# A change to a kernel

A Trainium2 kernel in raw Bass. Each change is traced through the code before it is run; then its result is given, and at the end why.

## The inputs

From the reference program:

~~~python
D_MODEL = 1024
BATCH = 1
SEQ = 256
DEPTH = 1
CHUNK = 64
EPS = 1e-6
GLA_HEADS = 4
GLA_DK = 128
GLA_DV = 128
GLA_LOWRANK = 16
GLA_TAU = 16.0
GLA_QK = GLA_HEADS * GLA_DK
GLA_V = GLA_HEADS * GLA_DV
SGU_GROUPS = 4
SGU_GROUP_DIM = 128
SGU_BLOCK = 128
SGU_W = SGU_GROUPS * SGU_GROUP_DIM
PEER_HEADS = 8
PEER_DKEY = 256
PEER_NKEYS = 128
PEER_TOPK = 16
PEER_EXPERTS = PEER_NKEYS * PEER_NKEYS
PEER_TOKEN_BLOCK = 128
IN_COLS = (GLA_QK, GLA_QK, GLA_V, GLA_V, GLA_LOWRANK, SGU_W, SGU_W, D_MODEL, D_MODEL)
IN_WIDTH = sum(IN_COLS)
ATTN_HEADS = 8
ATTN_QK_DIM = 32
ATTN_V_DIM = 2 * ATTN_QK_DIM
ATTN_WIDTH = ATTN_HEADS * ATTN_V_DIM
Q_BLOCK = 128
SSM_HEADS = 16
SSM_HEAD_DIM = 64
SSM_WIDTH = SSM_HEADS * SSM_HEAD_DIM
SSM_GROUPS = 2
SSM_HEADS_PER_GROUP = SSM_HEADS // SSM_GROUPS
SSM_STATE = 128
CONV_WIDTH = 4
CHUNK_2 = 128
MIX_WIDTH = ATTN_WIDTH + SSM_WIDTH
D_FF = 2816
Q_COLS = ATTN_HEADS * 2 * ATTN_QK_DIM
K_COLS = ATTN_HEADS * 2 * ATTN_QK_DIM
def setup_inputs(seed=0):
    out = dict(first_inputs(seed))
    for name, value in second_inputs(seed + 1).items():
        if name != "x":
            out[name + "_2"] = value
    return out
def setup_inputs(seed=0):
    import zlib
    import numpy as np
    out = dict(_drawn_inputs(seed))
    spreads = {}
    factors = {'gla_norm_g': 7.925,
     'sgu_ln_g': 11.824,
     'sgu_ln_b': 11.82,
     'sgu_b': 8.311,
     'lambda_q1_2': 8.0,
     'lambda_k1_2': 6.248,
     'lambda_k2_2': 45.925,
     'attn_subln_g_2': 3.068,
     'conv_b_2': 3.429,
     'ffn2_post_g_2': 3.571,
     'norm2_g': 2.829}
    for name, (base, spread) in spreads.items():
        noise = np.random.default_rng([zlib.crc32(name.encode()), seed]).standard_normal(out[name].shape)
        drawn = base * np.exp(spread * noise) if base else spread * noise
        out[name] = __import__('jax').numpy.asarray(drawn.astype(out[name].dtype))
    for name, factor in factors.items():
        out[name] = (out[name] * factor).astype(out[name].dtype)
    return out
~~~

## The kernel

This version passes the check below. Parts that the changes do not touch are left out, as marked.

~~~python
import math
from contextlib import ExitStack
import concourse.bass as bass
from concourse import mybir
P = 128
T, D = 256, 1024
NT, NK = T // P, D // P
RING = 3
PART = 1024
ITEM = 2 * PART
NBUF = 3
EPS = 1e-6
GLA_H, GLA_TAU, CH = 4, 16.0, 64
# ... lines 14 to 20 stand in the diff
AT_H, AT_D, AT_V = 8, 32, 64
LAMBDA_INIT = 0.8 - 0.6 * math.exp(0.0)
SSM_H, SSM_G, SSM_P = 16, 2, 64
XC = 12
# ... lines 25 to 30 left out
EXP0 = WQ0 + 2 * 4
FFA0 = EXP0 + P
FFI = 3 * NF // 2
MIX0 = FFA0 + FFI
RAW2 = MIX0 + 2 * 8
# ... lines 36 to 41 stand in the diff
S_END = S_FFB + 3 * NF
COLS = {}
_at = 0
for _name, _n in (("norm1", 8), ("norm2", 8), ("gla", 4), ("ffa", 8), ("mix", 8), ("ffb", 8), ("subln", 1),
                  ("ssm", 8), ("convw", XC * CONVW), ("convb", XC), ("sgub", 4)):
    COLS[_name] = (_at, _n)
    _at += _n
# ... lines 49 to 51 left out
_parts, _counted = 0, 0
def _part(main=None, other=None):
    global _parts, _counted
    if main is None and other is None:
        _counted += 1
        PART_END[_parts] = ("part_used", _counted)
    else:
        PART_END[_parts] = other or ("main", main)
    _parts += 1
def _use(*names_who):
    for name, who in names_who:
        USE_PART[name] = _parts - 1
        MAIN.append((name, who))
def _by_feature(a, b, wa, wb):
    _part(), _part(main=a), _use((a, wa)), _part(), _part(main=b), _use((b, wb))
def _by_token(a, b, who):
    _part(), _part(), _part(), _part(main=b), _use((a, who), (b, who))
# ... lines 69 to 86 left out
assert _parts == S_WQ
for _h in range(8):
    _part(), _part(main=f"wq{_h}"), _use((f"wq{_h}", "act"))
    if _h:
# ... lines 91 to 98 stand in the diff
def _feed_forward(base, last):
    _part(), _part(other=("gu_done", base + 1))
    for f in range(NF - 1):
        _part(), _part(other=("gu_done", base + f + 2)), _part(other=("fa_used", (NF - 1) * (base > 0) + f + 1))
    _part(main=last + "3")
    _use(*[(f"{last}{i}", "dve") for i in range(4)])
assert _parts == S_FFA
# ... lines 106 to 115 left out
_use(*[(f"at{i}", "dve") for i in range(16)], ("cum", "act"), ("cb", "dve"), *[(f"ss{i}", "act") for i in range(8)],
     *[(f"yd{i}", "dve") for i in range(4)], ("st0", "act"), ("st1", "act"), ("yo0", "dve"), ("yo1", "dve"),
     ("ao0", "dve"), ("ao1", "dve"), *[(f"wm{i}", "dve") for i in range(4)])
assert _parts == S_FFB
FFB_COUNT = _counted
# ... lines 121 to 127 stand in the diff
           ("xs", 4), ("bm", 1), ("pt", 6), ("att", 2), ("ssm", 4), ("ffb", 4)]
T_AT, _n = {}, 0
for _name, _k in TSTAGES:
    T_AT[_name] = _n
    _n += _k
def reads_upto(i, who):
    return sum(1 for _, e in MAIN[:i + 1] if e == who)
def program(nc, x, panels1, experts, ffa, panels2, ffb, cols, w_low, w_gate_up, w_sgu, k12, w_dt,
# ... lines 136 to 144 left out
    with ctx:
        def sb(name, shape, dt=f32):
            return ctx.enter_context(nc.sbuf_tensor(name, shape, dt))
        def sem(name):
            return ctx.enter_context(nc.semaphore(name))
        raw = sb("raw", [P, RING, ITEM])
        whi = sb("whi", [P, NBUF, PART], f32r)
        wlo = sb("wlo", [P, NBUF, PART], bf16)
# ... lines 153 to 156 left out
        HAh, HAl = sb("HAh", [P, 2, T], f32r), sb("HAl", [P, 2, T], f32r)
        HAb = sb("HAb", [P, 2, T], bf16)
# ... lines 159 to 165 left out
        ps = ctx.enter_context(nc.psum_tensor("ps", [P, 8, 512], f32))
        def col(name, k=0):
            a, n = COLS[name]
            assert k < n
            return C[:, a + k:a + k + 1]
        class Cut:
            def __init__(self, at=0):
                self.at = at
            def __call__(self, *dims):
                n = math.prod(dims)
                v = arena[:, self.at:self.at + n]
                self.at += n
                assert self.at <= P * T, self.at
                if len(dims) == 2:
                    v = v.rearrange("p (a b) -> p a b", a=dims[0])
                if len(dims) == 3:
                    v = v.rearrange("p (a b c) -> p a b c", a=dims[0], b=dims[1])
                return v
        cut = Cut()
        XN = cut(NT, D)
        Kk, V, R, SU, SV = (cut(NT, 512) for _ in range(5))
# ... lines 187 to 195 left out
        MDEC, WG, ALR = cut(P), cut(512), cut(T)
        C2 = cut(2)
        KS = cut(2, P)
# ... lines 199 to 205 stand in the diff
        VAL = cut(NT, 16, TOPK)
        IDF = cut(NT, 16, TOPK)
        BEST = cut(NT, P)
        GS = cut(NT, P)
        IA, IB = cut(NT, P), cut(NT, P)
        I1S, I2S = cut(NT, P), cut(NT, P)
        IDX = cut(NT, 16, TOPK).bitcast(u32)
# ... lines 213 to 218 stand in the diff
        XRAW = cut(XC, T + CONVW - 1)
        XBC = cut(XC, T)
        Z = cut(NT, D)
# ... lines 222 to 242 left out
        AT = Cut(2048)(24, P)
        at_aout = 2048 + XC * (T + CONVW - 1) + XC * T + 2048 + 2048 + 1024 + 4096 + 6144
        TA = [TA0, Cut(at_aout)(SSM_H, P)]
# ... lines 246 to 248 left out
        ASQ = prf[:, 3072:4096].rearrange("p (t n) -> p t n", t=NT)
        SSQ = prf[:, 4096:6144].rearrange("p (t n) -> p t n", t=NT)
        MIXA = AQ
# ... lines 252 to 258 stand in the diff
        slot_ready = [sem(f"slot_ready{s}") for s in range(RING)]
        part_hi, part_lo, part_used = sem("part_hi"), sem("part_lo"), sem("part_used")
        raw_used, xt_hi, xt_lo, xt_b = sem("raw_used"), sem("xt_hi"), sem("xt_lo"), sem("xt_b")
        x_in, consts_in, rows_in = sem("x_in"), sem("consts_in"), sem("rows_in")
        final_in, post_in, mix_in, out_done = sem("final_in"), sem("post_in"), sem("mix_in"), sem("out_done")
        pool_const, pool_const2 = sem("pool_const"), sem("pool_const2")
        dve_step, act_step, dve_hidden = sem("dve_step"), sem("act_step"), sem("dve_hidden")
        main_done = sem("main_done")
        main_read = {"act": sem("main_read_act"), "dve": sem("main_read_dve")}
        t_done = sem("t_done")
        t_read = [sem("t_read_0"), sem("t_read_1")]
        norm_sq, norm_ms, norm_sd, norm_out = sem("norm_sq"), sem("norm_ms"), sem("norm_sd"), sem("norm_out")
        x_new = sem("x_new")
        gla_abs, gla_ln, gla_l, gla_e = sem("gla_abs"), sem("gla_ln"), sem("gla_l"), sem("gla_e")
        gla_kd, gla_state = sem("gla_kd"), sem("gla_state")
        head_ms, head_sd = sem("head_ms"), sem("head_sd")
        ya_ready, vn_ready, yb_ready, merged, masked = (sem("ya_ready"), sem("vn_ready"), sem("yb_ready"),
# ... lines 276 to 282 stand in the diff
        conv_out, conv_silu = sem("conv_out"), sem("conv_silu")
        lam_sum, lam_exp = sem("lam_sum"), sem("lam_exp")
        att_max, att_exp, att_a, att_y = sem("att_max"), sem("att_exp"), sem("att_a"), sem("att_y")
        ta_ready, xd_ready, xskip_ready, xds_ready = (sem("ta_ready"), sem("xd_ready"), sem("xskip_ready"),
                                                      sem("xds_ready"))
        w_ready, ssm_y = sem("w_ready"), sem("ssm_y")
        def bank(name):
            return ps[:, MAIN_AT[name] % 4]
# ... lines 291 to 302 left out
        def t_bank(stage, j):
            return ps[:, 6 + (T_AT[stage] + j) % 2]
# ... lines 305 to 308 left out
        STREAMS = ["n1", "n2", "ffa", "mix", "ffb"]
        def t_read_wait(eng, i):
            for stage, pairs in TSTAGES:
                j = i - T_AT[stage]
                if 0 <= j < pairs:
                    if stage in STREAMS:
                        eng.wait_ge(xt_lo, 4 * STREAMS.index(stage) + j + 1)
                    else:
                        before = sum(1 for s2, n2 in TSTAGES if s2 not in STREAMS for k in range(n2)
# ... lines 318 to 325 left out
        def item_of(p):
            return p // 2 if p < S_WQ else p // 2 + 8 if p < S_FFB else p // 2 + 14
        def half(item, h):
            return raw[:, item % RING, PART * h:PART * h + PART]
        def wait_part_used(eng, p):
# ... lines 331 to 333 left out
            else:
                eng.wait_ge({"part_used": part_used, "h_done": h_done, "a_used": a_used, "gu_done": gu_done,
                             "fa_used": fa_used}[kind], n)
        def round_part(act, p):
            act.wait_ge(slot_ready[item_of(p) % RING], 16 * (item_of(p) // RING + 1))
            if p >= NBUF:
                wait_part_used(act, p - NBUF)
            act.activation(whi[:, p % NBUF, :], half(item_of(p), p % 2), ACT.Copy).then_inc(part_hi, 1)
        def rest_part(eng, p):
            eng.wait_ge(part_hi, p + 1)
            eng.tensor_tensor(wlo[:, p % NBUF, :], half(item_of(p), p % 2), whi[:, p % NBUF, :].bitcast(f32),
                              ALU.subtract).then_inc(part_lo, 1)
        block = ctx.enter_context(nc.Block())
        @block.sync
        def _(sp):
            sp.dma_start(X[:, :, :], x.rearrange("a (n p) d -> p (a n) d", p=P)).then_inc(x_in, 16)
            def wait_item_used(item):
# ... lines 351 to 362 left out
                else:
                    p = 2 * (item if item < RAW1 else item - 8 if item < RAW2 else item - 14) + 1
                    sp.wait_ge(part_lo, p + 1)
            def load(item, src):
                if item >= RING:
                    wait_item_used(item - RING)
                sp.dma_start(raw[:, item % RING, :], src).then_inc(slot_ready[item % RING], 16)
            for j in range(EXP0):
# ... lines 371 to 377 stand in the diff
                with sp.Fori(0, turns, 1) as i:
                    for s in range(RING):
                        sp.wait_ge(part_lo, i * (2 * RING) + (split0 + 2 * s + 2))
                        sp.dma_start(raw[:, (item0 + s) % RING, :], src[i * RING + (RING + s)])\
# ... lines 382 to 388 stand in the diff
                load(MIX0 + j, panels2[j])
            stream(FFB0, FFI, ffb, S_FFB)
            sp.wait_ge(x_new, 6)
# ... lines 392 to 394 left out
        def _(pool):
            pool.iota(iota[:, :], pattern=[[1, P]], base=0, channel_multiplier=0,
# ... lines 397 to 402 left out
            pool.affine_select(out=ident[:, :], in_=ident[:, :], compare_op=ALU.not_equal, fill=1.0, base=0,
                               pattern=[[-1, P]], channel_multiplier=1).then_inc(pool_const, 1)
            pool.affine_select(out=MDEC, in_=MDEC, compare_op=ALU.is_gt, fill=0.0, base=0,
                               pattern=[[-1, P]], channel_multiplier=1).then_inc(pool_const, 1)
            pool.wait_ge(pool_const, 7)
            pool.affine_select(out=MDEC[:, 0:CH], in_=MDEC[:, 0:CH], compare_op=ALU.is_ge, fill=0.0, base=CH - 1,
                               pattern=[[0, CH]], channel_multiplier=-1).then_inc(pool_const, 1)
            pool.affine_select(out=C2[:, 0:1], in_=C2[:, 0:1], compare_op=ALU.is_ge, fill=0.0, base=CH - 1,
                               pattern=[[0, 1]], channel_multiplier=-1).then_inc(pool_const, 1)
            pool.affine_select(out=C2[:, 1:2], in_=C2[:, 1:2], compare_op=ALU.is_ge, fill=0.0, base=-CH,
# ... lines 413 to 419 left out
            for g in range(4):
                pool.affine_select(out=WS[:, g, 0:CH], in_=WS[:, g, 0:CH], compare_op=ALU.is_ge, fill=0.0,
                                   base=CH - 1, pattern=[[0, CH]], channel_multiplier=-1).then_inc(masked, 1)
# ... lines 423 to 429 stand in the diff
            pool.memset(MGT, 1.0).then_inc(pool_const2, 1)
            pool.memset(XRAW[:, :, 0:CONVW - 1], 0.0).then_inc(pool_const2, 1)
            pool.iota(DB[:, 0:P], pattern=[[1, P]], base=0, channel_multiplier=-1,
                      allow_small_or_imprecise_dtypes=True).then_inc(pool_const2, 1)
            pool.iota(DB[:, P:384], pattern=[[1, T]], base=-P, channel_multiplier=-1,
                      allow_small_or_imprecise_dtypes=True).then_inc(pool_const2, 1)
            pool.wait_ge(pool_const2, 5)
            pool.affine_select(out=MLE, in_=MLE, compare_op=ALU.is_ge, fill=0.0, base=0,
                               pattern=[[1, P]], channel_multiplier=-1).then_inc(pool_const2, 1)
            pool.affine_select(out=MGT, in_=MGT, compare_op=ALU.is_gt, fill=0.0, base=0,
                               pattern=[[-1, P]], channel_multiplier=1).then_inc(pool_const2, 1)
            pool.affine_select(out=DB[:, 0:P], in_=DB[:, 0:P], compare_op=ALU.is_ge, fill=-1e32, base=0,
                               pattern=[[-1, P]], channel_multiplier=1).then_inc(pool_const2, 1)
            pool.affine_select(out=DB[:, P:384], in_=DB[:, P:384], compare_op=ALU.is_ge, fill=-1e32, base=P,
# ... lines 444 to 471 left out
        def _(pe):
# ... lines 473 to 486 left out
            def u_part(out, p):
                wh = whi[:, p % NBUF].rearrange("p (k e) -> p k e", k=NK)
                wl = wlo[:, p % NBUF].rearrange("p (k e) -> p k e", k=NK)
                for k in range(NK):
                    last = products(out, (wh[:, k], wl[:, k]), (XTh[:, k], XTl[:, k], XTb[:, k]), False,
                                    k == 0, k == NK - 1)
                return last
# ... lines 494 to 502 left out
            def by_token(names, p):
                for name in names:
                    claim(pe, name)
                for j in range(4):
                    pe.wait_ge(part_lo, p + j + 1)
# ... lines 508 to 518 left out
            def by_feature(names, p):
                for c in range(2 * len(names)):
                    if c % 2 == 0:
                        claim(pe, names[c // 2])
                    pe.wait_ge(part_lo, p + c + 1)
                    u_part(bank(names[c // 2])[:, T * (c % 2):T * (c % 2) + T], p + c)\
                        .then_inc(main_done if c % 2 else part_used, 1)
            def raw_panel(names, items, acts, first=True, last_item=True):
                w512 = len(names) == 2
                for j, item in enumerate(items):
# ... lines 529 to 531 left out
                    pe.wait_ge(slot_ready[item % RING], 16 * (item // RING + 1))
                    w = raw[:, item % RING, :].rearrange("p (c n) -> p c n", n=512)
                    n_k = 4 if w512 else 2
                    end = last_item and j == len(items) - 1
# ... lines 536 to 551 left out
            transposes("n1", tiles(XN, NK))
# ... lines 553 to 612 left out
            transposes("ya", tiles(O, 4))
            pe.wait_ge(yb_ready, 1)
            transposes("yb", tiles(SU, 4))
            t_read_all(pe, "ya", 2)
            raw_panel([f"pa{i}" for i in range(4)], [RAW1, RAW1 + 1], [YAT[:, k] for k in range(4)])
            t_read_all(pe, "yb", 2)
            raw_panel([f"pb{i}" for i in range(4)], [RAW1 + 2, RAW1 + 3], [YBT[:, k] for k in range(4)])
            pe.wait_ge(merged, 1)
            transposes("mg", tiles(XN, NK))
            t_read_all(pe, "mg", 4)
# ... lines 623 to 625 left out
            transposes("n2", tiles(XN, NK))
            xt_ready(2)
            for h in range(PEER_H + 1):
                if h < PEER_H:
                    by_feature([f"wq{h}"], S_WQ + 2 * h)
                if h:
                    read_out(pe, f"wq{h - 1}")
                    claim(pe, f"sc{h - 1}")
                    for a in range(2):
                        for tt in range(NT):
                            c = P * (2 * a + tt)
                            last = pe.matmul(bank(f"sc{h - 1}")[:, c:c + P],
# ... lines 638 to 643 stand in the diff
                for j in range(ONES):
# ... lines 645 to 650 stand in the diff
                gate_products(g)
            with pe.Fori(1, T // (2 * ONES), 1) as pair:
                g = pair * 2
                for b in range(2):
# ... lines 655 to 670 stand in the diff
                last = v_part(exps, p, b, start, stop)
                if stop:
                    for ins in last:
                        ins.then_inc(main_done, 1)
                else:
# ... lines 676 to 690 stand in the diff
                fb = base
                def gate_up(f, p, lo, b, wait_bank=True):
                    pe.wait_ge(part_lo, lo)
                    if wait_bank:
                        pe.wait_ge(fa_ready, f + (fb - 1))
                    u_part(ps[:, 4 + b, 0:T], p).then_inc(part_used, 1)
                    pe.wait_ge(part_lo, lo + 1)
                    u_part(ps[:, 4 + b, T:2 * T], p + 1).then_inc(gu_done, 1)
                def down(f, p, lo, b, start=False, stop=False):
                    pe.wait_ge(part_lo, lo)
# ... lines 701 to 709 left out
                gate_up(0, s0, s0 + 1, 0, wait_bank=base > 0)
# ... lines 711 to 715 left out
                with pe.Fori(1, (NF - 2) // 2, 1) as i:
# ... lines 717 to 818 left out
            raw_panel(names, [RAW2 + 2 + j for j in range(4)], [MIXS[:, k] for k in range(NK)], first=False)
# ... lines 820 to 822 left out
            feed_forward(S_FFB, NF, [f"fb{i}" for i in range(4)])
        @block.scalar
        def _(act):
            steps = [0]
            parts = [0]
            def split_to(p):
                for q in range(parts[0], p + 1):
# ... lines 830 to 836 stand in the diff
                split_to(limit(USE_PART[name]))
                act.wait_ge(main_done, MAIN_AT[name] + 1)
                return bank(name)
            def after(name):
                split_to(limit(USE_PART[name]))
                read_out(act, name)
            def turned_pair(stage, j):
                split_to(limit(T_PART[stage]))
# ... lines 845 to 851 left out
            def norm_stats(i, parts):
                for n, part in enumerate(parts):
# ... lines 854 to 862 left out
            def turned(stage, pairs, dst, gain=None):
                for j in t_mine(1, stage, pairs):
                    turned_pair(stage, j)
                    for q in range(2):
                        k = 2 * j + q
                        last = act.activation(dst[:, k, :], t_bank(stage, j)[:, T * q:T * q + T], ACT.Copy,
# ... lines 869 to 902 left out
            for name, dst in (("su", SU), ("sv", SV)):
                for tt in range(NT):
                    b = take(f"{name}{tt}")
                    read_done(act.activation(dst[:, tt, :], b, ACT.Gelu_apprx_tanh))
# ... lines 907 to 913 left out
            turned("ya", 2, YAT, lambda k: col("gla", k))
            turned("yb", 2, YBT)
            turned("mg", 4, MT)
            act.wait_ge(x_new, 1)
            norm_stats(1, [X[:, tt, :] for tt in range(NT)])
            stream_hi("n2", "norm2")
            for h in range(PEER_H + 1):
                if h < PEER_H:
                    b = take(f"wq{h}")
                    read_done(act.activation(QP[:, 2 * h:2 * h + 2, :], b.rearrange("p (c t) -> p c t", c=2),
                                             ACT.Copy))
# ... lines 925 to 931 stand in the diff
            act.activation(gT, t_bank("idx", 1)[:, 0:T], ACT.Copy).then_inc(t_read[1], 1)
            t_read_wait(act, T_AT["idx"] + 1)
            def gate_scale(g, b):
                act.wait_ge(hot_ready, g + 1)
                for j in range(BY_ACT):
                    last = act.activation(ONE2[:, b, j, :], HOT2[:, b, j, :], ACT.Copy,
                                          scale=gT[:, bass.ds(g * ONES + j, 1)])
                last.then_inc(one_scaled, 1)
# ... lines 940 to 946 stand in the diff
            with act.Fori(1, T // (2 * ONES), 1) as pair:
                g = pair * 2
                for b in range(2):
# ... lines 950 to 967 stand in the diff
                    act.wait_ge(h_done, n + 2)
                    act.activation(whi[:, (p + 1) % NBUF, :], half(item_of(p), 1), ACT.Copy).then_inc(part_hi, 1)
                    expert_gelu(n, s % 2)
            parts[0] = S_EXP + 2 * P - 2
            split_to(S_EXP + 2 * P - 2)
            expert_gelu(P - 2, 0)
            split_to(S_EXP + 2 * P - 1)
            expert_gelu(P - 1, 1)
            split_to(S_FFA + 1)
# ... lines 977 to 987 left out
            def feed_forward(s0, base):
                def silu(f, b, wait_read=True):
                    act.wait_ge(gu_done, f + (base + 1))
                    if wait_read:
                        act.wait_ge(fa_ready, f + (base - 1))
                    act.activation(HID[:, b, :], ps[:, 4 + b, 0:T], ACT.Silu).then_inc(silu_done, 1)
                used = NF - 1 if base else 0
                counted = FFB_COUNT if base else FFA_COUNT
                split_to(s0 + 4)
                silu(0, 0, wait_read=False)
                split_to(s0 + 7)
                silu(1, 1, wait_read=False)
                with act.Fori(1, NF // 2 - 1, 1) as i:
                    for s in range(2):
                        f, p = i * 2 + s, s0 + 2 + 3 * s
                        for j in range(3):
                            q = p + j
                            act.wait_ge(slot_ready[item_of(q) % RING], i * 16 + 16 * (item_of(q) // RING + 1))
                            if j == 0:
                                act.wait_ge(part_used, f + (counted + 1))
                            elif j == 1:
                                act.wait_ge(gu_done, f + (base + 1))
                            else:
                                act.wait_ge(fa_used, f + used)
                            act.activation(whi[:, q % NBUF, :], half(item_of(q), q % 2), ACT.Copy)\
                               .then_inc(part_hi, 1)
# ... lines 1014 to 1048 left out
            def to_tokens(j):
# ... lines 1050 to 1052 left out
                act.activation(dst, b, ACT.Copy).then_inc(t_read[1], 1)
# ... lines 1054 to 1074 left out
            for j in t_mine(1, "pt", 6):
                turned_pair("pt", j)
                act.activation(AT[:, 4 * j:4 * j + 4, :], t_bank("pt", j).rearrange("p (a q) -> p a q", a=4),
                               ACT.Copy).then_inc(t_read[1], 1)
            decays(1)
            for g in range(2):
                b = take(f"st{g}")
                read_done(act.activation(SSTATE[:, g, :], b, ACT.Copy))
# ... lines 1083 to 1091 left out
            feed_forward(S_FFB, NF)
            norm_stats(8, [take(f"fb{i}") for i in range(4)])
        @block.vector
        def _(dve):
            steps = [0]
# ... lines 1097 to 1107 stand in the diff
                split_to(limit(USE_PART[name]))
                dve.wait_ge(main_done, MAIN_AT[name] + 1)
                return bank(name)
            def after(name):
                split_to(limit(USE_PART[name]))
                read_out(dve, name)
            def turned_pair(stage, j):
                split_to(limit(T_PART[stage]))
# ... lines 1116 to 1122 left out
            def norm_scale(i, parts, gain=1.0):
                dve.wait_ge(norm_sq, i + 1)
                if parts == 4:
                    s = nst[:, i % 2, 0:4].rearrange("p (t h) -> p t h", t=2)
                    link(dve.tensor_tensor(nst[:, i % 2, 4:6], s[:, :, 0], s[:, :, 1], ALU.add))
                    src = nst[:, i % 2, 4:6]
                else:
                    src = nst[:, i % 2, 0:2]
                dve.tensor_scalar(nst[:, i % 2, 4:6], src, 1.0 / D, EPS, ALU.mult, ALU.add).then_inc(norm_ms, 1)
# ... lines 1132 to 1158 left out
            def turned(stage, pairs, dst, gain=None):
                for j in t_mine(0, stage, pairs):
                    turned_pair(stage, j)
                    for q in range(2):
                        k = 2 * j + q
                        src = t_bank(stage, j)[:, T * q:T * q + T]
# ... lines 1165 to 1195 left out
            for name, dst in (("k", Kk), ("v", V)):
                for tt in range(NT):
                    if name == "k" and tt == 0:
                        dve.wait_ge(gla_ln, 1)
                        dve.tensor_tensor(L, L, ZA, ALU.subtract).then_inc(gla_l, 1)
# ... lines 1201 to 1310 left out
            dve.tensor_tensor(gs, best, best[:, :, 0:1].broadcast_to([P, NT * PEER_H, TOPK]), ALU.subtract)\
# ... lines 1312 to 1327 left out
            dve.wait_ge(top_exp, 1)
            pst = PST.rearrange("p t h -> p (t h)")
            link(dve.tensor_reduce(pst, gs, AX, ALU.add))
# ... lines 1331 to 1337 stand in the diff
            dve.sem_inc(t_read[0], 1)
            t_read_wait(dve, T_AT["idx"] + 1)
            def one_hots(g, b):
                def hots(out, idx, n):
                    shape = [P, n, P]
                    return dve.tensor_tensor(out, iota[:, :].unsqueeze(1).broadcast_to(shape),
                                             idx[:, bass.ds(g * ONES, n)].unsqueeze(2).broadcast_to(shape),
                                             ALU.is_equal)
                hots(HOT2[:, b, 0:BY_ACT, :], i2T, BY_ACT).then_inc(hot_ready, 1)
                hots(ONE1[:, b], i1T, ONES)
                for j in range(BY_ACT, ONES):
                    t1 = bass.ds(g * ONES + j, 1)
# ... lines 1350 to 1382 stand in the diff
                                          whi[:, (p + j) % NBUF, :].bitcast(f32), ALU.subtract).then_inc(part_lo, 1)
                        if j == 0:
                            expert_gate(n, s % 2)
            parts[0] = S_EXP + 2 * P - 2
            split_to(S_EXP + 2 * P - 2)
            expert_gate(P - 2, 0)
            split_to(S_EXP + 2 * P - 1)
            expert_gate(P - 1, 1)
            split_to(S_FFA + 1)
# ... lines 1392 to 1405 left out
            def feed_forward(s0, base):
                used = NF - 1 if base else 0
                def times_up(f, b, wait_used=True):
                    dve.wait_ge(silu_done, f + (base + 1))
# ... lines 1410 to 1421 stand in the diff
                times_up(0, 0, wait_used=False)
                split_to(s0 + 7)
                times_up(1, 1, wait_used=False)
                with dve.Fori(1, NF // 2 - 1, 1) as i:
                    for s in range(2):
                        f, p = i * 2 + s, s0 + 2 + 3 * s
                        for j in range(3):
                            q = p + j
                            dve.wait_ge(part_hi, f * 3 + (s0 + 3 + j))
                            dve.tensor_tensor(wlo[:, q % NBUF, :], half(item_of(q), q % 2),
                                              whi[:, q % NBUF, :].bitcast(f32), ALU.subtract).then_inc(part_lo, 1)
                        times_up(f, s)
                parts[0] = s0 + 3 * NF - 4
                split_to(s0 + 3 * NF - 2)
                times_up(NF - 2, 0)
                split_to(s0 + 3 * NF - 1)
                times_up(NF - 1, 1)
                if not base:
                    split_to(S_MIX + 1)
# ... lines 1441 to 1571 left out
            feed_forward(S_FFB, NF)
            post_norm(8, [f"fb{i}" for i in range(4)], 0.5, 3)
def kernel(**inputs):
    import numpy as np
    import concourse.bacc as bacc
    from concourse.bass_utils import run_bass_kernel_spmd as run
    a = {k: np.asarray(v) for k, v in inputs.items()}
    def items(parts):
        return parts.reshape(-1, 2, P, PART).transpose(0, 2, 1, 3).reshape(-1, P, ITEM)
    def tok(w):
        return items(w.reshape(4, 2, P, 512).transpose(0, 2, 1, 3).reshape(4, P, PART))
    def feat(w):
        return items(w.reshape(NK, P, 4, P).transpose(2, 1, 0, 3).reshape(4, P, PART))
    def wide(w):
        return items(w.reshape(4, P, D))
    def features(v, n):
        return v.reshape(n, P).T
    w_in = a["w_in"][0]
    at1 = {"q": 0, "k": 512, "v": 1024, "r": 1536, "su": 2064, "sv": 2576, "ga0": 3088, "ga1": 3600, "gb0": 4112,
           "gb1": 4624}
    p1 = [(feat if n == "q" else tok)(w_in[:, c:c + 512]) for n, c in at1.items()]
    p1 += [wide(a["w_branch_a"][0]), wide(a["w_branch_b"][0])]
    p1 += [tok(a["w_out"][0][:, 512 * j:512 * j + 512]) for j in range(2)]
# ... lines 1595 to 1602 stand in the diff
        down = a[f"ffn{n}_w_down_2"][0].reshape(NF, 1, P, D)
        steps = np.concatenate([gu[1:], down[:-1]], axis=1).reshape(-1, P, PART)
        return items(np.concatenate([gu[0], steps, down[-1]]))
    w2 = a["w_in_2"][0]
    at2 = {"xbc0": 2560, "xbc1": 3072, "xbc2": 3584, "z0": 1536, "z1": 2048, "aq": 0, "ak": 512, "av": 1024}
    p2 = [(feat if n[0] in "xa" and n != "av" else tok)(w2[:, c:c + 512]) for n, c in at2.items()]
    p2 += [wide(a["w_out_2"][0][512 * j:512 * j + 512]) for j in range(3)]
    cols = np.concatenate([
        features(a["norm1_g"][0], 8), features(a["norm2_g"][0], 8), features(a["gla_norm_g"][0], 4),
        features(a["ffn1_pre_g_2"][0], 8), features(a["mix_pre_g_2"][0], 8), features(a["ffn2_pre_g_2"][0], 8),
        np.tile(a["attn_subln_g_2"][0], 2)[:, None], features(a["ssm_norm_g_2"][0], 8),
        a["conv_w_2"][0].reshape(CONVW, XC, P).transpose(2, 1, 0).reshape(P, -1),
        features(a["conv_b_2"][0], XC), a["sgu_b"][0].T], axis=1)
    arrays = {
        "x": a["x"], "panels1": np.concatenate(p1), "experts": experts, "ffa": ffn(1), "panels2": np.concatenate(p2),
        "ffb": ffn(2), "cols": cols,
        "w_low": w_in[:, 2048:2064].reshape(NK, P, LOWR).transpose(1, 0, 2),
        "w_gate_up": np.concatenate([a["w_gate_up"][0], a["b_gate"]]),
        "w_sgu": a["sgu_w"][0].transpose(2, 0, 1),
        "k12": np.stack([a["peer_k1"][0].T, a["peer_k2"][0].T], axis=1),
        "w_dt": w2[:, 4096:4112].reshape(NK, P, SSM_H).transpose(1, 0, 2),
        "row_ln": np.concatenate([a["sgu_ln_g"], a["sgu_ln_b"]]),
        "row_post": np.stack([a["final_g"], a["ffn1_post_g_2"][0], a["mix_post_g_2"][0], a["ffn2_post_g_2"][0]]),
        "row_small": np.concatenate([a["dt_bias_2"], a["a_log_2"], a["d_skip_2"]]),
        "row_lam": np.concatenate([a[f"lambda_{n}_2"] for n in ("q1", "k1", "q2", "k2")]),
    }
    arrays = {f"in_{n}": np.ascontiguousarray(v) for n, v in arrays.items()}
    nc = bacc.Bacc("TRN2", target_bir_lowering=False, num_devices=1)
    args = [nc.dram_tensor(n, v.shape, mybir.dt.from_np(v.dtype), kind="ExternalInput").ap()
            for n, v in arrays.items()]
# ... lines 1633 to 1636 left out
~~~

## The check

Each version is built for the chip and then run in the instruction-level simulator with its race detector on. The run must end, and the outputs must be finite and agree with the reference within bounds. A version can fail by a data race, a semaphore race, a deadlock, NaN or inf, wrong values, a read of memory that it has not written, or a refusal by the build. The simulator fills memory that was never written with NaN and refuses most reads of bytes that still belong to an earlier tile.

## Change 1, to the kernel above

~~~diff
--- before.py
+++ after.py
@@ -14,7 +14,7 @@
 LOWR = 16
 PEER_H, TOPK, NKEYS = 8, 16, 128
 ONES = 8
-BY_ACT = 5
+BY_ACT = 6
 NEG = -3.0e38
 FF = 2816
 NF = FF // P
@@ -36,6 +36,10 @@
 FFB0 = RAW2 + 2 * 3
 ITEMS = FFB0 + FFI
 S_WQ, S_EXP = 40, 56
+EARLY = 24
+S_PRE = S_EXP + EARLY
+S_LATE = S_EXP + 2 * EARLY
+UN = 2 * NBUF
 S_FFA = S_EXP + 2 * P
 S_MIX = S_FFA + 3 * NF
 S_FFB = S_MIX + 32
@@ -91,8 +95,13 @@
         _use((f"sc{_h - 1}", "act"))
 _use(("sc7", "act"))
 assert _parts == S_EXP
-_part(other=("h_done", 1)), _part(other=("h_done", 2))
-for _n in range(P - 2):
+for _n in range(EARLY):
+    _part(other=("h_done", _n + 1))
+for _n in range(EARLY):
+    _part(other=("a_used", _n + 1))
+assert _parts == S_LATE and EARLY % UN == 0 and (P - 2 - EARLY) % UN == 0
+_part(other=("h_done", EARLY + 1)), _part(other=("h_done", EARLY + 2))
+for _n in range(EARLY, P - 2):
     _part(other=("h_done", _n + 3)), _part(other=("a_used", _n + 1))
 _part(other=("a_used", P - 1)), _part(main="ex3")
 _use(*[(f"ex{i}", "dve") for i in range(4)])
@@ -121,7 +130,7 @@
 _feed_forward(NF, "fb")
 assert _parts == S_END
 MAIN_AT = {name: i for i, (name, _) in enumerate(MAIN)}
-T_PART = {"n1": -1, "ya": S_WQ - 1, "yb": S_WQ - 1, "mg": S_WQ - 1, "n2": S_WQ, "idx": S_EXP - 2,
+T_PART = {"n1": -1, "ya": S_WQ - 1, "yb": S_WQ - 1, "mg": S_WQ - 1, "n2": S_WQ, "idx": S_PRE - 1,
           "ffa": S_FFA - 1, "mix": S_MIX - 1, "xs": S_FFB - 1, "bm": S_FFB - 1, "pt": S_FFB - 1, "att": S_FFB - 1,
           "ssm": S_FFB - 1, "ffb": S_FFB}
 TSTAGES = [("n1", 4), ("ya", 2), ("yb", 2), ("mg", 4), ("n2", 4), ("idx", 2), ("ffa", 4), ("mix", 4),
@@ -199,7 +208,7 @@
         WL = cut(NK, LOWR)
         DEC = cut(16)
         BNS, MV = cut(NT, 6), cut(NT, 2)
-        cut = Cut()
+        cut = Cut(EARLY * T)
         SC = cut(16, NT, P)
         CAND = cut(NT, PEER_H, 256)
         PICK = cut(TOPK * NT * P // 2).bitcast(bf16).rearrange("p (j n) -> p j n", j=TOPK)
@@ -213,6 +222,7 @@
         CI = cut(NT, P).bitcast(u32)
         CIA = cut(NT, P).bitcast(u32)
         PST = cut(NT, PEER_H)
+        assert cut.at <= 24064
         G = arena[:, :].rearrange("p (c t) -> p c t", c=P)
         cut = Cut()
         XN2 = cut(NT, D)
@@ -252,7 +262,8 @@
         MIXS = XBC[:, 0:8, :]
         HID, HAf = sel[:, 0:2], sel[:, 2]
         FG = XBC.rearrange("p c t -> p (c t)")[:, 0:D]
-        ones_slot = (EXP0 + 2) % RING
+        ones_item = EXP0 + EARLY // 2 + 2
+        ones_slot = ones_item % RING
         ONE1 = whi[:, 0:2].rearrange("p b (j c) -> p b j c", j=ONES)
         HOT2 = wlo[:, 0:2].rearrange("p b (j c) -> p b j c", j=ONES)
         ONE2 = raw[:, ones_slot].rearrange("p (b j c) -> p b j c", b=2, j=ONES)
@@ -276,7 +287,7 @@
                                                         sem("merged"), sem("masked"))
         top_shift, top_exp, sel_ready = sem("top_shift"), sem("top_exp"), sem("sel_ready")
         hot_ready, one_ready, one_scaled = sem("hot_ready"), sem("one_ready"), sem("one_scaled")
-        gate_mm, gate_out = sem("gate_mm"), sem("gate_out")
+        gate_mm, gate_out, gate_mul = sem("gate_mm"), sem("gate_out"), sem("gate_mul")
         h_done, gelu_done, a_ready, a_used = sem("h_done"), sem("gelu_done"), sem("a_ready"), sem("a_used")
         gu_done, silu_done, fa_ready, fa_used = sem("gu_done"), sem("silu_done"), sem("fa_ready"), sem("fa_used")
         dt_abs, dt_ln, ad_ready = sem("dt_abs"), sem("dt_ln"), sem("ad_ready")
@@ -371,7 +382,7 @@
                 load(j, panels1[j])
             def stream(item0, count, src, split0):
                 for j in range(RING):
-                    if item0 + j == EXP0 + 2:
+                    if item0 + j == ones_item:
                         sp.wait_ge(gate_mm, T // ONES)
                     load(item0 + j, src[j])
                 turns = (count - RING) // RING
@@ -382,7 +393,8 @@
                           .then_inc(slot_ready[(item0 + s) % RING], 16)
                 for j in range(RING * (turns + 1), count):
                     load(item0 + j, src[j])
-            stream(EXP0, P, experts, S_EXP)
+            stream(EXP0, EARLY // 2, experts, S_EXP)
+            stream(EXP0 + EARLY // 2, P - EARLY // 2, experts[EARLY // 2:], S_PRE)
             sp.dma_start(FG, row_post[0:1, :].broadcast_to([P, D])).then_inc(final_in, 16)
             stream(FFA0, FFI, ffa, S_FFA)
             for j in range(FFB0 - MIX0):
@@ -423,7 +435,7 @@
             stream_b(0)
             stream_b(1)
             pool.wait_ge(part_lo, S_WQ)
-            for p in range(S_WQ, S_EXP):
+            for p in range(S_WQ, S_PRE):
                 rest_part(pool, p)
             pool.wait_ge(x_new, 2)
             pool.memset(MLE, 1.0).then_inc(pool_const2, 1)
@@ -638,6 +650,18 @@
                                              QP[:, 2 * (h - 1) + a, P * tt:P * tt + P], KS[:, a, :], start=True,
                                              stop=True)
                     last.then_inc(main_done, 1)
+            def hidden(p, b):
+                u_part(ps[:, 4 + b, 0:T], p).then_inc(h_done, 1)
+            for n in range(UN):
+                pe.wait_ge(part_lo, S_EXP + n + 1)
+                if n >= 2:
+                    pe.wait_ge(gelu_done, n - 1)
+                hidden(S_EXP + n, n % 2)
+            with pe.Fori(1, EARLY // UN, 1) as i:
+                for s in range(UN):
+                    pe.wait_ge(part_lo, i * UN + (S_EXP + s + 1))
+                    pe.wait_ge(gelu_done, i * UN + (s - 1))
+                    hidden(S_EXP + s, s % 2)
             pe.wait_ge(sel_ready, 1)
             transposes("idx", [s[:, tt, :] for s in (I1S, I2S, GS) for tt in range(NT)])
             def gate_products(b):
@@ -645,6 +669,7 @@
                     last = pe.matmul(ps[:, 4 + 2 * b + j // 4, P * (j % 4):P * (j % 4) + P],
                                      ONE1[:, b, j, :].bitcast(f32), ONE2[:, b, j, :], start=True, stop=True)
                 last.then_inc(gate_mm, 1)
+            pe.wait_ge(gelu_done, EARLY)
             for g in range(2):
                 pe.wait_ge(one_ready, g + 1)
                 pe.wait_ge(one_scaled, g + 1)
@@ -655,16 +680,16 @@
                     pe.wait_ge(one_ready, g + (b + 1))
                     pe.wait_ge(one_scaled, g + (b + 1))
                     pe.wait_ge(gate_out, g + (b - 1))
+                    pe.wait_ge(gate_mul, g + (b - 1))
                     gate_products(b)
             pe.wait_ge(gate_out, T // ONES)
+            pe.wait_ge(gate_mul, T // ONES)
             exps = [bank(f"ex{i}") for i in range(4)]
-            def hidden(p, b):
-                u_part(ps[:, 4 + b, 0:T], p).then_inc(h_done, 1)
-            def expert(n, u, b, start=False, wait_bank=True):
+            def expert(n, u, b):
                 pe.wait_ge(part_lo, n * 2 + (S_EXP + 3))
                 pe.wait_ge(gelu_done, n + 1)
                 hidden(u, b)
-                output(n, u + 1, n * 2 + (S_EXP + 4), b, start)
+                output(n, u + 1, n * 2 + (S_EXP + 4), b)
             def output(n, p, lo, b, start=False, stop=False):
                 pe.wait_ge(part_lo, lo)
                 pe.wait_ge(a_ready, n + 1)
@@ -676,15 +701,17 @@
                     last[-1].then_inc(a_used, 1)
             for i in range(4):
                 claim(pe, f"ex{i}")
+            for n in range(UN):
+                output(n, S_PRE + n, S_PRE + n + 1, n % 2, start=(n == 0))
+            with pe.Fori(1, EARLY // UN, 1) as i:
+                for s in range(UN):
+                    output(i * UN + s, S_PRE + s, i * UN + (S_PRE + s + 1), s % 2)
             for b in range(2):
-                pe.wait_ge(part_lo, S_EXP + b + 1)
-                hidden(S_EXP + b, b)
-            UN = 2 * NBUF
-            for n in range(UN):
-                expert(n, S_EXP + 2 + 2 * n, n % 2, start=(n == 0))
-            with pe.Fori(1, (P - 2) // UN, 1) as i:
+                pe.wait_ge(part_lo, S_LATE + b + 1)
+                hidden(S_LATE + b, b)
+            with pe.Fori(0, (P - 2 - EARLY) // UN, 1) as i:
                 for s in range(UN):
-                    expert(i * UN + s, S_EXP + 2 + 2 * s, s % 2)
+                    expert(i * UN + (EARLY + s), S_LATE + 2 + 2 * s, s % 2)
             output(P - 2, S_EXP + 2 * P - 2, S_EXP + 2 * P - 1, 0)
             output(P - 1, S_EXP + 2 * P - 1, S_EXP + 2 * P, 1, stop=True)
             def feed_forward(s0, base, outs):
@@ -830,7 +857,7 @@
                     round_part(act, q)
                 parts[0] = max(parts[0], p + 1)
             def limit(p):
-                for end in (S_WQ, S_EXP, S_FFB, S_END):
+                for end in (S_WQ, S_PRE, S_FFB, S_END):
                     if p < end:
                         return min(p + 2, end - 1)
             def take(name):
@@ -925,7 +952,24 @@
                 if h:
                     b = take(f"sc{h - 1}")
                     read_done(act.activation(SC[:, 2 * h - 2:2 * h].rearrange("p a t k -> p (a t k)"), b, ACT.Copy))
-            split_to(S_EXP)
+            def early_gelu(n, b):
+                act.wait_ge(h_done, n + 1)
+                act.activation(G[:, n, :], ps[:, 4 + b, 0:T], ACT.Gelu_apprx_tanh).then_inc(gelu_done, 1)
+            for n in range(UN):
+                split_to(S_EXP + n + 2)
+                early_gelu(n, n % 2)
+            with act.Fori(1, EARLY // UN - 1, 1) as i:
+                for s in range(UN):
+                    n, p = i * UN + s, S_EXP + s + 2
+                    act.wait_ge(slot_ready[item_of(p) % RING], i * 16 + 16 * (item_of(p) // RING + 1))
+                    act.wait_ge(h_done, n)
+                    act.activation(whi[:, p % NBUF, :], half(item_of(p), p % 2), ACT.Copy).then_inc(part_hi, 1)
+                    early_gelu(n, s % 2)
+            parts[0] = S_PRE - UN + 2
+            for n in range(EARLY - UN, EARLY):
+                split_to(min(S_EXP + n + 2, S_PRE - 1))
+                early_gelu(n, n % 2)
+            split_to(S_PRE)
             act.wait_ge(top_shift, 1)
             act.activation(GS, GS, ACT.Exp).then_inc(top_exp, 1)
             turned_pair("idx", 1)
@@ -940,7 +984,8 @@
             def gate_copy(g, b):
                 act.wait_ge(gate_mm, g + 1)
                 src = ps[:, 4 + 2 * b:6 + 2 * b, :].rearrange("p k (j c) -> p c (k j)", j=4)
-                act.activation(G[:, :, bass.ds(g * ONES, ONES)], src, ACT.Copy).then_inc(gate_out, 1)
+                act.activation(G[:, EARLY:, bass.ds(g * ONES, ONES)], src[:, EARLY:], ACT.Copy).then_inc(gate_out, 1)
+            act.wait_ge(part_lo, S_PRE)
             gate_scale(0, 0)
             gate_scale(1, 1)
             gate_copy(0, 0)
@@ -950,18 +995,24 @@
                     gate_scale(g + b, b)
                     gate_copy(g + (b - 1), 1 - b)
             gate_copy(T // ONES - 1, 1)
-            def expert_gelu(n, b, wait_read=True):
+            def expert_gelu(n, b):
                 act.wait_ge(h_done, n + 1)
-                if wait_read:
-                    act.wait_ge(a_ready, n - 1)
+                act.wait_ge(a_ready, n - 1)
                 act.activation(HID[:, b, :], ps[:, 4 + b, 0:T], ACT.Gelu_apprx_tanh).then_inc(gelu_done, 1)
-            UN = 2 * NBUF
-            for n in range(UN):
+            split_to(S_PRE + UN - 1)
+            with act.Fori(1, EARLY // UN, 1) as i:
+                for s in range(UN):
+                    n, p = i * UN + s, S_PRE + s
+                    act.wait_ge(slot_ready[item_of(p) % RING], i * 16 + 16 * (item_of(p) // RING + 1))
+                    act.wait_ge(a_used, n - 2)
+                    act.activation(whi[:, p % NBUF, :], half(item_of(p), p % 2), ACT.Copy).then_inc(part_hi, 1)
+            parts[0] = S_LATE
+            for n in range(EARLY, EARLY + UN):
                 split_to(S_EXP + 3 + 2 * n)
-                expert_gelu(n, n % 2, wait_read=(n >= 2))
-            with act.Fori(1, (P - 2) // UN, 1) as i:
+                expert_gelu(n, n % 2)
+            with act.Fori(1, (P - 2 - EARLY) // UN, 1) as i:
                 for s in range(UN):
-                    n, p = i * UN + s, S_EXP + 2 + 2 * s
+                    n, p = i * UN + (EARLY + s), S_LATE + 2 + 2 * s
                     act.wait_ge(slot_ready[item_of(p) % RING], i * (2 * 16) + 16 * (item_of(p) // RING + 1))
                     act.wait_ge(a_used, n - 1)
                     act.activation(whi[:, p % NBUF, :], half(item_of(p), 0), ACT.Copy).then_inc(part_hi, 1)
@@ -1097,11 +1148,11 @@
             parts = [0]
             def split_to(p):
                 for q in range(parts[0], p + 1):
-                    if not S_WQ <= q < S_EXP:
+                    if not S_WQ <= q < S_PRE:
                         rest_part(dve, q)
                 parts[0] = max(parts[0], p + 1)
             def limit(p):
-                for end in (S_WQ, S_EXP, S_FFB, S_END):
+                for end in (S_WQ, S_PRE, S_FFB, S_END):
                     if p < end:
                         return min(p + 2, end - 1)
             def take(name):
@@ -1331,7 +1382,8 @@
             link(dve.reciprocal(pst, pst))
             dve.tensor_tensor(gs, gs, pst.unsqueeze(2).broadcast_to([P, NT * PEER_H, TOPK]), ALU.mult)\
                .then_inc(sel_ready, 1)
-            split_to(S_EXP)
+            dve.wait_ge(gelu_done, EARLY)
+            split_to(S_PRE)
             turned_pair("idx", 0)
             dve.tensor_copy(i1T, t_bank("idx", 0)[:, 0:T])
             link(dve.tensor_copy(i2T, t_bank("idx", 0)[:, T:2 * T]))
@@ -1350,33 +1402,57 @@
                     ins = dve.tensor_scalar(ONE2[:, b, j, :], iota[:, :], i2T[:, t1], gT[:, t1], ALU.is_equal,
                                             ALU.mult)
                 ins.then_inc(one_ready, 1)
+            def gate_times(g, b):
+                src = ps[:, 4 + 2 * b:6 + 2 * b, :].rearrange("p k (j c) -> p c (k j)", j=4)[:, 0:EARLY]
+                early = G[:, 0:EARLY, bass.ds(g * ONES, ONES)]
+                dve.tensor_tensor(early, early, src, ALU.mult).then_inc(gate_mul, 1)
             for g in range(2):
                 one_hots(g, g)
             with dve.Fori(1, T // (2 * ONES), 1) as pair:
                 g = pair * 2
                 for b in range(2):
                     dve.wait_ge(gate_mm, g + (b - 1))
+                    gate_times(g + (b - 2), b)
                     one_hots(g + b, b)
-            def expert_gate(n, b, wait_used=True):
-                dve.wait_ge(gelu_done, n + 1)
-                if wait_used or n:
-                    dve.wait_ge(a_ready, n)
-                dve.tensor_tensor(HAf, HID[:, b, :], G[:, n, :], ALU.mult).then_inc(dve_hidden, 1)
-                dve.wait_ge(dve_hidden, n * 2 + 1)
+            for b in range(2):
+                dve.wait_ge(gate_mm, T // ONES - 1 + b)
+                gate_times(T // ONES - 2 + b, b)
+            dve.wait_ge(gate_mul, T // ONES)
+            def early_hidden(n, b, wait_used=True):
                 if wait_used:
                     dve.wait_ge(a_used, n - 1)
+                dve.tensor_copy(HAb[:, b, :], G[:, n, :])
+                dve.tensor_copy(HAh[:, b, :], G[:, n, :]).then_inc(dve_hidden, 1)
+                dve.wait_ge(dve_hidden, n + 1)
+                dve.tensor_tensor(HAl[:, b, :], G[:, n, :], HAh[:, b, :].bitcast(f32), ALU.subtract).then_inc(a_ready, 1)
+            for n in range(UN):
+                early_hidden(n, n % 2, wait_used=(n >= 2))
+                split_to(S_PRE + n + 1)
+            with dve.Fori(1, EARLY // UN, 1) as i:
+                for s in range(UN):
+                    n, p = i * UN + s, S_PRE + s + 1
+                    early_hidden(n, s % 2)
+                    dve.wait_ge(part_hi, n + (S_PRE + 2))
+                    dve.tensor_tensor(wlo[:, p % NBUF, :], half(item_of(p), p % 2), whi[:, p % NBUF, :].bitcast(f32),
+                                      ALU.subtract).then_inc(part_lo, 1)
+            parts[0] = S_LATE + 1
+            def expert_gate(n, b):
+                dve.wait_ge(gelu_done, n + 1)
+                dve.wait_ge(a_ready, n)
+                dve.tensor_tensor(HAf, HID[:, b, :], G[:, n, :], ALU.mult).then_inc(dve_hidden, 1)
+                dve.wait_ge(dve_hidden, n * 2 + (1 - EARLY))
+                dve.wait_ge(a_used, n - 1)
                 dve.tensor_copy(HAb[:, b, :], HAf)
                 dve.tensor_copy(HAh[:, b, :], HAf).then_inc(dve_hidden, 1)
-                dve.wait_ge(dve_hidden, n * 2 + 2)
+                dve.wait_ge(dve_hidden, n * 2 + (2 - EARLY))
                 dve.tensor_tensor(HAl[:, b, :], HAf, HAh[:, b, :].bitcast(f32), ALU.subtract).then_inc(a_ready, 1)
-            UN = 2 * NBUF
-            for n in range(UN):
+            for n in range(EARLY, EARLY + UN):
                 split_to(S_EXP + 2 + 2 * n)
-                expert_gate(n, n % 2, wait_used=(n >= 2))
+                expert_gate(n, n % 2)
                 split_to(S_EXP + 3 + 2 * n)
-            with dve.Fori(1, (P - 2) // UN, 1) as i:
+            with dve.Fori(1, (P - 2 - EARLY) // UN, 1) as i:
                 for s in range(UN):
-                    n, p = i * UN + s, S_EXP + 2 + 2 * s
+                    n, p = i * UN + (EARLY + s), S_LATE + 2 + 2 * s
                     for j in range(2):
                         dve.wait_ge(part_hi, n * 2 + (S_EXP + 3 + j))
                         dve.tensor_tensor(wlo[:, (p + j) % NBUF, :], half(item_of(p), j),
@@ -1410,12 +1486,12 @@
                     if wait_used or f or base:
                         dve.wait_ge(fa_ready, f + base)
                     dve.tensor_tensor(HAf, HID[:, b, :], ps[:, 4 + b, T:2 * T], ALU.mult).then_inc(dve_hidden, 1)
-                    dve.wait_ge(dve_hidden, f * 2 + (2 * (P + base) + 1))
+                    dve.wait_ge(dve_hidden, f * 2 + (2 * (P + base) - EARLY + 1))
                     if wait_used:
                         dve.wait_ge(fa_used, f + (used - 1))
                     dve.tensor_copy(HAb[:, b, :], HAf)
                     dve.tensor_copy(HAh[:, b, :], HAf).then_inc(dve_hidden, 1)
-                    dve.wait_ge(dve_hidden, f * 2 + (2 * (P + base) + 2))
+                    dve.wait_ge(dve_hidden, f * 2 + (2 * (P + base) - EARLY + 2))
                     dve.tensor_tensor(HAl[:, b, :], HAf, HAh[:, b, :].bitcast(f32), ALU.subtract)\
                        .then_inc(fa_ready, 1)
                 split_to(s0 + 4)
@@ -1595,8 +1671,8 @@
     p1 += [feat(a["peer_wq"][0][:, 512 * j:512 * j + 512]) for j in range(4)]
     u = a["peer_u"][0].reshape(P, P, NK, P).transpose(1, 3, 2, 0).reshape(P, P, PART)
     v = a["peer_v"][0].reshape(P, P, D).transpose(1, 0, 2)
-    between = np.stack([u[2:], v[:-2]], axis=1).reshape(-1, P, PART)
-    experts = items(np.concatenate([u[:2], between, v[-2:]]))
+    between = np.stack([u[EARLY + 2:], v[EARLY:-2]], axis=1).reshape(-1, P, PART)
+    experts = items(np.concatenate([u[:EARLY], v[:EARLY], u[EARLY:EARLY + 2], between, v[-2:]]))
     def ffn(n):
         gu = np.stack([a[f"ffn{n}_w_{w}_2"][0].reshape(NK, P, NF, P).transpose(2, 1, 0, 3).reshape(NF, P, PART)
                        for w in ("gate", "up")], axis=1)
~~~

### Trace

1. Hunks in order.
- BY_ACT goes 5 to 6.
- New constants: EARLY=24, S_PRE=80, S_LATE=104, UN=6.
- PART_END is reordered: 24 u parts, 24 v parts, then pairs.
- T_PART["idx"]=79.
- The peer scratch cut starts at 24·256=6144, with an assert at 24064.
- ones_item moves. Semaphore gate_mul is added.
- SP streams the experts in two calls. Pool splits up to S_PRE.
- PE adds `hidden` before idx and early `output` after the gates.
- ACT adds early_gelu into G. gate_copy is limited to G[:, EARLY:].
- DVE adds gate_times and early_hidden. dve_hidden thresholds shift by 24.
- The host reorders `experts`.

2. Data order. The host gives u[0:24], v[0:24], u[24:26], then 102 pairs (u[26:], v[24:-2]), then v[-2:]. That is 24+24+2+204+2=256 parts, or 128 items. Part 58+2n is u[n+2] and 59+2n is v[n] for n from 24 to 125; part 80+n is v[n] below that. PART_END agrees: h_done n+3 and a_used n+1.

3. SP. EXP0=item_of(56)=36. The first stream has 12 items: 3 loads, then turns=(12-3)//3=3, nothing left. The second has item0=48, count 116, turns=37, so 3+111=114 and two tail loads. Load 48 waits on item 45, p=75, part_lo≥76. ones_item=36+12+2=50, slot 2; `sp.wait_ge(gate_mm, T // ONES)` stands before its load. Items 48 and 49 load without it, so part 80 can arrive before the gates.

4. `limit` now ends at S_PRE. At `take("wq7")`, USE_PART=55 gives split_to(57). Part 57 needs part 54 used, which PE signals after the first half of wq7, before sc6. Part 56 needs item 36, whose load waits part_lo≥52, supplied by Pool. No cycle.

5. Early hidden. ACT n=0..5 splits 58..63. The loop i=1,2 has n=6..17, p=64..75. The wait `h_done, n` frees part p-3=55+n, which is right. Six parts are three items, one per slot, so i*16 fits. parts[0]=76, and the tail splits 76..79. PE hidden n waits part_lo 57+n and gelu_done n-1, so bank 4+n%2 was read by gelu n-2. At n=23: part_lo 80, gelu_done 22. Pool supplies every lo part 56..79 and DVE is not needed, so a slow top-k blocks nothing.

6. Does G[:,0:24] (arena 0..6143) hit live data? XN sits at 0..2047 and is read by the n2 transposes, which precede h_done on PE. The scratch starts at 6144. Printed sizes are 4096+4096+2048+512+512+256+256+512+512+512+256+256+16=13840, ending at 19984, and the assert at 24064 bounds them. The offsets of KS and QP are left out, so they are not judged.

7. ONE1 is whi 0,1; HOT2 is wlo 0,1; ONE2 is raw slot 2. Parts 78 and 79 use slots 0 and 1; item 47 uses raw slot 2. DVE waits gelu_done 24, which implies all h_done and part_lo 80. ACT has waited on h_done 24 and has `act.wait_ge(part_lo, S_PRE)`. Part 80 uses buffer slot 2 and raw slot 0. All three overlays are clear.

8. Gates. PE waits gelu_done 24 before banks 4,5; one_ready and one_scaled cover the idx reads of 6,7. Product g waits gate_out g-1 and gate_mul g-1, the reads of g-2. DVE: hots 0,1; then gate_mm 1, times 0, hots 2. The last pair are times 30 (gate_mm 31) and times 31 (gate_mm 32). Thirty-two times in all, and gate_mul 32 is reachable. The index g+(b-2) starts at 0. The tensor_tensor has one PSUM input and one SBUF input, which is legal.

9. BY_ACT=6: ACT scales j 0..5, DVE writes 6 and 7, HOT2 holds 8. The counts of hot_ready and one_ready stay at one per group.

10. Does gate_times collide with gate_copy? Both start on gate_mm g+1 and read banks 4+2b and 5+2b, at different columns, with no order between them. The Trainium skill's PSUM page says that ScalarE and VectorE reading one bank and quadrant at once raise PSUM_COLLISION on the chip, reads against reads included. No line orders them. The addresses differ and neither access writes PSUM, so an overlap-based detector has no conflicting pair; whether the simulator checks banks for read pairs is not shown. In SBUF, DVE writes G rows 0..23 and ACT rows 24..127, disjoint. This stays open.

11. Early output. ACT splits 81..85 with ends h_done 23, h_done 24, a_used 1, 2, 3. The loop n=6..23 has p=80+n; a_used n-2 frees part 77+n. DVE early_hidden(n) waits a_used n-1 for HA[b]; the loop part 81+n waits part_hi 82+n. At n=23 that is part 104, part_hi 105; ACT makes it in the next prologue after a_used 22. PE output n waits part_lo 81+n: output 23 needs 104, given at DVE n=22. No cycle. The in-place gate products are fenced by `dve.wait_ge(gate_mul, T // ONES)`.

12. Late start, n=24. ACT split_to(107): 107 needs part 104 used, h_done 25. PE hidden(104) needs part_lo 105, given by DVE at n=23. DVE splits 105 and 106. PE expert(24) waits part_lo 107, gelu_done 25, then part_lo 108 and a_ready 25. DVE's gate waits a_ready 24, reached. PE's 17 trips give n=24..125. The ACT and DVE loops begin at n=30 with part 118, after split_to(117). Slot step i*32 for 12 parts fits.

13. dve_hidden. It is 24 after the early part. Expert 24 waits 48-23=25, then 26. The last expert ends at 256-24=232, and the feed-forward waits 233. Correct.

14. FG is loaded at arena 5156..6179 (2048+12·259 onward), over G rows 20..24. The last expert load depends on part_lo near the end, given by DVE long after it read those rows. Ordered.

15. Weighing. Counts, buffers and orders close throughout. The riskiest access is gate_times beside gate_copy in one PSUM bank; the memory side closes with gate_out and gate_mul before PE rewrites, but the read pair is closed by no line. It would be a bank conflict only if reads are checked against reads. The likelier forecast is that the version passes.

Verdict before the run: it passes the check (chance of passing: 66 in 100).

### Result

The version failed with a data race.

~~~text
PsumBankConflict: PSUM bank conflict (core 0): DVE READ(ps) and the earlier Activation READ(ps) both use PSUM bank 4, partitions 0-31, and nothing orders them: the earlier instruction is Activation instruction #194 and engine DVE is only synchronized with Activation instructions through #187.
Prior Instruction I-5271 : ACT Activation wait:S[gate_mm]>=1 out=[dt.float32@arena_set+6144:[[32768, 128], [256, 104], [1, 8]]] in=[dt.float32@ps_set+2072:[[4096, 128], [1, 104], [128, 8]], 0, 1, 0] func=ActivationFunctionType.Copy  update:S[gate_out]++1
Current Instruction I-6813 : DVE TensorTensor out=[dt.float32@arena_set:R[DVE_tmp_6820][[32768, 128], [256, 24], [1, 8]]] in=[dt.float32@arena_set:R[DVE_tmp_6820][[32768, 128], [256, 24], [1, 8]], dt.float32@ps_set+2048:[[4096, 128], [1, 24], [128, 8]]] op=AluOpType.mult  update:S[gate_mul]++1
~~~

## Trying a fix

Step 10 found this read pair: the prior instruction is `gate_copy(0, 0)` at ps+2072, the current one `gate_times` at ps+2048, both in bank 4. DVE knows Activation only through #187, not #194. A repair must make each `gate_times` wait for its group's `gate_out`.

~~~diff
--- before.py
+++ after.py
@@ -1404,4 +1404,5 @@
                 ins.then_inc(one_ready, 1)
             def gate_times(g, b):
+                dve.wait_ge(gate_out, g + 1)
                 src = ps[:, 4 + 2 * b:6 + 2 * b, :].rearrange("p k (j c) -> p c (k j)", j=4)[:, 0:EARLY]
                 early = G[:, 0:EARLY, bass.ds(g * ONES, ONES)]
~~~

Group g's DVE read now follows its ACT read, and `gate_mul` already holds PE's rewrite of the banks, hence ACT's read of group g+2. No cycle appears: ACT issues copy k-2 before scale k, while DVE needs copy k-2 before hots k. The final waits, 31 and 32, are reachable. The main risk is a fault in the early output or expert phases, which the run had not reached; their recounted thresholds agree, so passing is likelier. Chance of passing: 84 in 100.

The patched version passed the check.

The run confirms that ordering each copy before its `gate_times` removes the conflict and that the later phases pass the check; the patched version was not run on a chip. The patch cures the fault. The "must" in the try is too strict: any order between the two reads of a group would do, for instance `gate_copy` waiting for `gate_mul` of its group. The patch gives up the overlap of the two reads, and since `one_hots(g + b, b)` follows `gate_times`, VectorE's mask writes for group g+2 now also stand behind copy g. The rest of the change stays.

## Why change 1 failed

The rule that decides the case is on the Trainium skill's PSUM page: two engines on one bank and quadrant need an order between them, even when both only read and their columns differ. Before the change `gate_copy` was the only reader of these banks in the gate phase, so PE's waits on `gate_out` were enough.

A chip would be harmed when the reads overlap: the page reports PSUM_COLLISION with status 1004 and mostly wrong data for the colliding readers. This kernel on a chip: not run.

The trace in hindsight. Step 10 found the exact pair and wrote "No line orders them", then left it open because "an overlap-based detector has no conflicting pair". That test by address was the wrong one: the PSUM page cited in the same step counts reads against reads, and the check's race detector applies the rule by bank. Both engines start on `gate_mm`, and the failing `gate_times` has no `gate_out` wait; that was enough to forecast a failure by a race.

Step 15 then said that "Counts, buffers and orders close throughout", which contradicts step 10, and treated the read pair as a doubt about the tool. The `gate_mul` wait on PE orders the next write but says nothing about the two readers. Step 8's waits between PE and each reader hold, and the patched version still relies on them.

To carry over. When a change lets a second engine access a PSUM bank and quadrant that another engine uses, look for an order between the two accesses, even if both only read. It may be a direct wait or a chain of waits through a third engine; a shared wait on the producer and disjoint columns do not give one.
